# A change to a kernel

A Trainium2 kernel in raw Bass. Each change is traced through the code before it is run; then its result is given, and at the end why.

## The inputs

From the reference program:

~~~python
D_MODEL = 1024
BATCH = 1
SEQ = 512
DEPTH = 2
DEC_BATCH = 8
DEC_SEQ = 16
PAST_LEN = 512
CHUNK = 64
N_MIXERS = 2
N_ATTN_LAYERS = (DEPTH + 1) // 2
N_SSM_LAYERS = DEPTH // 2
N_HEADS = 16
HEAD_DIM = D_MODEL // N_HEADS
N_KV_HEADS = 4
GQ = N_HEADS // N_KV_HEADS
IDX_HEADS = 8
IDX_DIM = 64
TOPK_MAX = 256
QBLOCK = 128
IDX_SCALE = (IDX_HEADS * IDX_DIM) ** -0.5
ATTN_SCALE = HEAD_DIM ** -0.5
ATTN_IN_COLS = N_HEADS * HEAD_DIM + 2 * N_KV_HEADS * HEAD_DIM + IDX_HEADS * IDX_DIM + IDX_DIM + IDX_HEADS
NUM_BUCKETS = 32
MAX_DISTANCE = 128
EXPAND = 2
D_INNER = EXPAND * D_MODEL
SSM_HEAD_DIM = 64
SSM_HEADS = D_INNER // SSM_HEAD_DIM
SSM_GROUPS = 8
HEADS_PER_GROUP = SSM_HEADS // SSM_GROUPS
D_STATE = 128
D_CONV = 4
CONV_DIM = D_INNER + 2 * SSM_GROUPS * D_STATE
SSM_IN_COLS = D_INNER + CONV_DIM + SSM_HEADS
D_FF = 4 * D_MODEL
EPS = 1e-6
kernel_name = 'dsa_mamba2_streaming_hybrid_step'
~~~

The reference program's inputs, by name, type and shape:

~~~text
x_prompt: float32 [1, 512, 1024]
x_sample: float32 [8, 16, 1024]
cache_k: float32 [1, 8, 512, 4, 64]
cache_v: float32 [1, 8, 512, 4, 64]
cache_idx_k: float32 [1, 8, 512, 64]
state_conv: float32 [1, 8, 3, 4096]
state_ssm: float32 [1, 8, 32, 64, 128]
rel_bias: float32 [32, 16]
norm_mix: float32 [2, 1024]
norm_ffn: float32 [2, 1024]
norm_final: float32 [1024]
attn_w_in: float32 [1, 1024, 2120]
attn_w_o: float32 [1, 1024, 1024]
ssm_w_in: float32 [1, 1024, 6176]
ssm_conv_w: float32 [1, 4, 4096]
ssm_conv_b: float32 [1, 4096]
ssm_dt_bias: float32 [1, 32]
ssm_a_log: float32 [1, 32]
ssm_d: float32 [1, 32]
ssm_norm: float32 [1, 2048]
ssm_w_out: float32 [1, 2048, 1024]
mlp_w_up: float32 [2, 1024, 4096]
mlp_w_down: float32 [2, 4096, 1024]
~~~

## The kernel

This version passes the check below. Parts that the changes do not touch are left out, as marked.

~~~python
import math
import numpy as np
import concourse.bass as bass
from concourse import mybir
F32 = mybir.dt.float32
F32R = mybir.dt.float32r
BF16 = mybir.dt.bfloat16
ACT = mybir.ActivationFunctionType
ALU = mybir.AluOpType
P = 128
D = 1024
KC = D // P
SEQ = 512
DB, DS, PAST = 8, 16, 512
T = SEQ + DB * DS
TH = T // 2
NT = T // P
NH, HD, NKV, GQ = 16, 64, 4, 4
IH, ID = 8, 64
# ... lines 20 to 28 left out
NB_, MAXD = 32, 128
DI = 2048
SH, SG, HPG, DSTATE, DCONV = 32, 8, 4, 128, 4
CD = DI + 2 * SG * DSTATE
O_DT = DI + CD
EPS = 1e-6
# ... lines 35 to 37 left out
NREL = 656
# ... lines 39 to 46 left out
def shape_constants():
# ... lines 48 to 59 left out
    sel = np.zeros((P, DS), np.float32)
# ... lines 61 to 69 left out
def build(nc, A, O, S):
    base = [16512]
    top = nc.sbuf_usable_end
    def at(name, shape, dt, offset):
        size = int(np.prod(shape[1:])) * (2 if dt == BF16 else 4)
        assert offset + size <= top, (name, offset + size, top)
        return nc.alloc_sbuf_tensor_at(name, list(shape), dt, offset=offset)
# ... lines 77 to 81 left out
    def sem(name):
        if name not in sems:
            sems[name] = nc.alloc_semaphore(name)
        return sems[name]
    xT = sb("xT", [P, KC, T])
    b1_at = base[0]
    b1H = sb("b1H", [P, KC, T], F32R); b1L = sb("b1L", [P, KC, T], F32R)
    b2_at = base[0]
# ... lines 90 to 92 left out
    WH = sb("WH", [P, 2, KC, P], F32R); WL = sb("WL", [P, 2, KC, P], F32R)
    RS = sb("RS", [P, T])
    sq_at = base[0]
    SQ = sb("SQ", [P, 2, T])
    ACC = sb("ACC", [P, T])
    cst = sb("cst", [P, 648])
    ident, tri, bdtri = cst[:, 0:128], cst[:, 128:256], cst[:, 256:384]
    after, bdafter, blk = cst[:, 384:512], cst[:, 512:640], cst[:, 640:648]
    sel = sb("sel", [P, DS])
# ... lines 102 to 105 left out
    vcol = sb("vcol", [P, 56])
    cw = sb("cw", [P, DCONV, CD // P]); cb_ = sb("cb_", [P, CD // P])
    rs5 = sb("rs5", [P, 3, NT])
    S0 = base[0]
    psum = nc.alloc_psum_tensor("psum", [P, 8, 512], F32)
    def bank(i, n=512, k=1):
        return psum[:, i, 0:n] if k == 1 else psum[:, i:i + k, :].rearrange("p a b -> p (a b)")[:, 0:n]
    def out_all(slot, rows=slice(0, P)):
# ... lines 114 to 118 left out
    w_lo = sem("w_lo")
    mm_done = sem("mm_done")
    out_free = sem("out_free")
    c_in = sem("constants_landed")
    passed = sem("waits_passed")
    x_ready = sem("x_ready"); gx_hi = sem("gx_hi"); gx_lo = sem("gx_lo")
    sq_ready = sem("sq_ready"); acc_done = sem("acc_done")
    rs_step = sem("rs_step")
    class Block:
        def __init__(self, c, v=0):
            self.c, self.v = c, v
            self.slot, self.n, self.use = c % 2, c + 2 * v, c // 2 + v
            self.first = isinstance(v, int) and c + 2 * v < 2
    def settled(eng):
        eng.sem_inc(passed, 1)
    def load_slab(sp, b, src):
        if not b.first:
            sp.wait_ge(w_lo, b.n - 1)
            if not isinstance(b.v, int):
                settled(sp)
        for s, d in src:
            sp.dma_start(d(W[:, b.slot]), s).then_inc(w_landed[b.slot], 16)
    def slab(w, r0, c0, n=P):
        v = w[bass.ds(r0, D), :].rearrange("(k p) c -> p k c", p=P)
        return [(v[:, 4 * i:4 * i + 4, bass.ds(c0, n)], lambda t, i=i: t[:, 4 * i:4 * i + 4, 0:n])
                for i in range(2)]
    def split_hi(act, b, by_four=0):
        act.wait_ge(w_landed[b.slot], 32 * (b.use + 1 + by_four))
        if not b.first:
            act.wait_ge(mm_done, b.n - 1)
        act.activation(WH[:, b.slot], W[:, b.slot], ACT.Copy).then_inc(w_hi, 1)
    def split_lo(dve, b):
# ... lines 151 to 156 stand in the diff
            pe.wait_ge(out_free, b.n - 1)
        for k in range(KC):
            if ready:
                pe.wait_ge(ready[0], ready[1] + k + 1)
            if isinstance(between, list):
# ... lines 162 to 172 stand in the diff
        act.wait_ge(*ready)
        if H is not None:
            act.activation(H[:, d], xT[:, d], ACT.Copy, scale=vcol[:, g + d:g + d + 1]).then_inc(gx_hi, 1)
        if n >= 2:
            act.wait_ge(acc_done, n - 1)
        act.activation(SQ[:, n % 2], xT[:, d], ACT.Square).then_inc(sq_ready, 1)
    def chunk_lo(dve, n, d, g, H, L):
        dve.wait_ge(gx_hi, n + 1)
        dve.scalar_tensor_tensor(L[:, d], xT[:, d], vcol[:, g + d:g + d + 1], H[:, d].bitcast(F32),
                                 ALU.mult, ALU.subtract).then_inc(gx_lo, 1)
    def chunk_pool(pool, n):
        pool.wait_ge(sq_ready, n + 1)
        if n % 8 == 0:
            if n:
                pool.wait_ge(rs_step, 4 * (n // 8))
            pool.tensor_copy(ACC[:], SQ[:, n % 2]).then_inc(acc_done, 1)
        else:
# ... lines 190 to 195 stand in the diff
            last = pe.matmul(psum[:, 4, t:t + 1], ACC[:, t * P:(t + 1) * P], ones[:], start=True, stop=True)
# ... lines 197 to 210 stand in the diff
        dve.tensor_tensor(rs5[:, 1], rs5[:, 1], rs5[:, 2], ALU.mult).then_inc(rs_step, 1)
    def norm_pe_spread(pe, nu):
        pe.wait_ge(rs_step, 4 * nu + 3)
        for t in range(NT):
            last = pe.matmul(psum[:, 5 + t // 4, (t % 4) * P:(t % 4 + 1) * P],
                             rs5[:, 1, t:t + 1].broadcast_to([P, P]), ident, start=True, stop=True)
        last.then_inc(rs_step, 1)
    rs_ready = sem("rs_ready")
    def norm_act_copy(act, nu):
        act.wait_ge(rs_step, 4 * nu + 4)
        act.activation(RS[:, 0:512], bank(5), ACT.Copy).then_inc(rs_ready, 1)
        act.activation(RS[:, 512:T], bank(6, P), ACT.Copy).then_inc(rs_ready, 1)
    x_stage = at("x_stage", [P, NT, D], F32, S0)
    v_stage = at("v_stage", [P, 3, P], F32, S0 + 20480)
    oh_stage = at("oh_stage", [NB_, NREL], F32, S0 + 22016)
    rb_stage = at("rb_stage", [NB_, NH], F32, S0 + 24640)
    tb_stage = at("tb_stage", [NH, NREL], F32, S0 + 24704)
    rep_stage = at("rep_stage", [P, DB, P], F32, b2_at)
    qG = at("qG", [P, KC, T], F32, b2_at)
    qiT = at("qiT", [P, 4, T], F32, b2_at + 20480)
    kT = at("kT", [P, 2, T], F32, b2_at + 30720)
    vT = at("vT", [P, 2, T], F32, b2_at + 35840)
    s1 = [S0]
    def sa(name, shape, dt=F32):
        t = at(name, shape, dt, s1[0])
        s1[0] += (int(np.prod(shape[1:])) * (2 if dt == BF16 else 4) + 31) // 32 * 32
        return t
    OFF = [0, 128, 384, 768]
# ... lines 239 to 260 left out
    wtok = sa("wtok", [P, 4, IH])
# ... lines 262 to 270 left out
    OT = at("OT", [P, 512], F32, g2 - T * 4)
    kvtok = sa("kvtok", [P, NT, 512])
    KP = at("KP", [P, 2, 4, 256], F32, b2_at + 20480)
    VN = at("VN", [DS, 2, 256], F32, b2_at + 35840)
    nmx = sa("nmx", [P, 2, 8])
    sums = sa("sums", [P, 2, 8]); rinv = sa("rinv", [P, 2, 8])
    PRS = at("PRS", [P, 2, KEYS_S], F32, g3)
    kpT = at("kpT", [P, 2, KEYS_S], F32, sq_at)
    kitok = at("kitok", [P, NT, ID], F32, sq_at + 4224)
    qst = at("qst", [P, 2, P], F32, sq_at + 4224 + 1280)
    osm = at("osm", [P, 2, P], F32, sq_at + 4224 + 1280 + 1024)
    def slab_g1(b):
        w = A["attn_w_in"][0]
        if b < B_KI:
            return slab(w, 0, O_QI + P * b)
        if b == B_KI:
            return slab(w, 0, O_KI, ID + IH)
        if b < B_Q:
            return slab(w, 0, O_K + P * (b - B_K))
        c = b - B_Q
        h = 8 * (c // 4) + c % 4
        wv = w.rearrange("(k p) c -> p k c", p=P)
        return [(wv[:, :, h * HD:(h + 1) * HD], lambda t: t[:, :, 0:HD]),
                (wv[:, :, (h + 4) * HD:(h + 5) * HD], lambda t: t[:, :, HD:P])]
    def slab_o(c0):
# ... lines 296 to 311 stand in the diff
    iqs = sem("sample_index_products"); iR = sem("sample_index_weighted")
    isl = sem("sample_index_selected"); isc = sem("sample_index_copied")
    iss = [sem("sample_scores_stored0"), sem("sample_scores_stored1")]
# ... lines 315 to 334 left out
    def add_to_x(dve, b, d):
        dve.wait_ge(mm_done, b.n + 1)
        xd = xT[:, d] if isinstance(d, int) else xT[:, bass.ds(d, 1)].rearrange("p o t -> p (o t)")
        dve.tensor_tensor(halves(xd), out_all(b.slot), halves(xd), ALU.add).then_inc(out_free, 1)
# ... lines 339 to 345 left out
    def mlp_sp(sp, B, layer, stop=None):
# ... lines 347 to 354 left out
    def mlp_pe(pe, B, layer, nu):
        def quarter(q):
            n0 = 32 * layer + 8 * q
# ... lines 358 to 371 left out
    def mlp_act(act, B, layer, nu, g, last):
        def up(b, n, m, first=False):
# ... lines 374 to 376 left out
            act.activation(mlp_t[:, b.slot], mlp_t[:, b.slot], ACT.Square).then_inc(a_sq, 1)
            act.wait_ge(a_sq, n + 1)
            act.activation(at_chunk(b1H, m), mlp_t[:, b.slot], ACT.Copy).then_inc(a_hi, 1)
        def quarter(q):
            n0 = 32 * layer + 8 * q
# ... lines 382 to 403 left out
    def mlp_dve(dve, B, layer, nu, g, last):
        def up(b, n, m, first=False):
            dve.wait_ge(mm_done, b.n + 1)
# ... lines 407 to 415 left out
        def quarter(q):
            n0 = 32 * layer + 8 * q
            if isinstance(q, int) and q == 0:
                split_lo(dve, Block(B + 2))
                norm_dve_recip(dve, nu)
                dve.wait_ge(rs_ready, 2 * nu + 2)
# ... lines 422 to 599 left out
    def ssm_pe_steps(pe, g, u):
        E, L = (g is not None), (u is not None)
# ... lines 602 to 637 left out
    def pe_decays(pe):
        pe.wait_ge(dts_, 18)
        pe.wait_ge(rs_ready, 6)
        pe.wait_ge(newton, 12)
# ... lines 642 to 648 left out
    def conv_evac(dve, g, j):
        b, m, s = Block(B_SSM + j, 3 * g), 4 * g + j, j % 2
        dve.wait_ge(mm_done, b.n + 1)
# ... lines 652 to 660 left out
    def conv_taps(dve, g, j):
# ... lines 662 to 667 left out
        for tap in range(DCONV):
            w = cw[:, tap, bass.ds(c, 1)]
            if tap:
                dve.wait_ge(cvs, 4 * m + tap)
                dve.scalar_tensor_tensor(conv_out[:, s, 0:NCV], raw[:, s, tap:tap + NCV], w, conv_out[:, s, 0:NCV],
                                         ALU.mult, ALU.add).then_inc(cvs, 1)
            else:
                dve.tensor_scalar(conv_out[:, s, 0:NCV], raw[:, s, 0:NCV], w, None, ALU.mult).then_inc(cvs, 1)
    def sample_states(dve, u, p):
        dve.wait_ge(tFS, 2 * u + p + 1)
        dve.wait_ge(exq, 3 * u + 3)
        for b in range(DB):
            c = SEQ + DS * b + DS - 1
            dve.scalar_tensor_tensor(prev[:, p, b], prev[:, p, b], EXp[:, p, c:c + 1], bank(4, 1024, 2)[:, b * P:(b + 1) * P],
                                     ALU.mult, ALU.add).then_inc(fss, 1)
# ... lines 683 to 705 left out
        for dst, f in ((xdt, dt_t), (xddt, ddt)):
# ... lines 707 to 752 left out
    def ssm_group_dve(dve, g, u):
        L = u is not None
# ... lines 755 to 814 left out
    def silu_rows(act, g, j):
        m, s, c = 4 * g + j, j % 2, conv_chunk(g, j)
        dst = (Bc[:], Cc[:], xs[:, 0], xs[:, 1])[j]
# ... lines 818 to 824 left out
        bias = cb_[:, bass.ds(c, 1)]
# ... lines 826 to 854 left out
    def exponents(act, g, halfway):
        act.wait_ge(exq, 3 * g + 3)
        act.wait_ge(acs, 3)
        for h in range(HPG):
            if h == 2:
                halfway()
            for t in range(NT):
                last = act.activation(Wm[:, h, t * P:(t + 1) * P], bc[:, h, t * P:(t + 1) * P], ACT.Relu,
                                      scale=-1.0, bias=acs_t[:, t, bass.ds(4 * g + h, 1)])
# ... lines 864 to 867 left out
    def ssm_group_act(act, g, u):
        L = u is not None
# ... lines 870 to 938 left out
    def ssm_group_pool(pool, g, u):
        L = u is not None
# ... lines 941 to 993 left out
        L, last = u is not None, isinstance(g, int) and g == SG - 1
# ... lines 995 to 1033 left out
    def y_split_act(act, k):
        act.wait_ge((y_ld[k // 4 % 2]), 16 * (k // 8 + 1)) if k < 14 else act.wait_ge(yo, 2 * (k // 2) + k % 2 + 1)
        if k == 0:
            act.wait_ge(mm_done, B_OUT)
        if k == 8:
            act.wait_ge(tY, 16)
        act.activation((b2H if k < 8 else b1H)[:, k % 8], y_chunk(k), ACT.Copy).then_inc(y_hi, 1)
    def y_split_dve(dve, k):
        H, L = (b2H, b2L) if k < 8 else (b1H, b1L)
# ... lines 1043 to 1054 left out
    def final_pe(pe):
# ... lines 1056 to 1062 left out
        pe.wait_ge(acc_done, 39)
# ... lines 1064 to 1067 left out
        pe.wait_ge(sq_ready, 40)
# ... lines 1069 to 1071 left out
        pe.wait_ge(yf, KC)
        for t in range(3):
            y_turn(pe, t, KC - 1).then_inc(yft, 1)
# ... lines 1075 to 1079 left out
    def final_act(act):
        act.wait_ge(fs_acc, 1)
        act.activation(y_sum[:, 0], psum[:, 2, 0:NT], ACT.Copy).then_inc(fs_cp, 1)
        act.wait_ge(fs_sum, 1)
        act.activation(rs5[:, 0], y_sum[:, 1], ACT.Sqrt, scale=1.0 / D, bias=eps[:]).then_inc(fs_rt, 1)
        act.wait_ge(fs_nw, 5)
        for t in (0, 2, 4):
            act.wait_ge(yft, t + 1)
            act.activation(y_tok[:, t], bank(y_banks[t], D, 2), ACT.Copy, scale=rs5[:, 1, t:t + 1]).then_inc(yfa, 1)
    def final_dve(dve):
        dve.wait_ge(fs_sq, 1)
        dve.wait_ge(fs_cp, 1)
        dve.tensor_tensor(y_sum[:, 1], psum[:, 3, 0:NT], y_sum[:, 0], ALU.add).then_inc(fs_sum, 1)
        dve.wait_ge(fs_rt, 1)
        dve.reciprocal(rs5[:, 1], rs5[:, 0]).then_inc(fs_nw, 1)
        dve.wait_ge(fs_nw, 1)
        dve.tensor_tensor(rs5[:, 2], rs5[:, 1], rs5[:, 1], ALU.mult).then_inc(fs_nw, 1)
        dve.wait_ge(fs_nw, 2)
        dve.scalar_tensor_tensor(rs5[:, 2], y_sum[:, 1], D * EPS, rs5[:, 2], ALU.add, ALU.mult).then_inc(fs_nw, 1)
        dve.wait_ge(fs_nw, 3)
        dve.tensor_scalar(rs5[:, 2], rs5[:, 2], -0.5 / D, 1.5, ALU.mult, ALU.add).then_inc(fs_nw, 1)
        dve.wait_ge(fs_nw, 4)
        dve.tensor_tensor(rs5[:, 1], rs5[:, 1], rs5[:, 2], ALU.mult).then_inc(fs_nw, 1)
        dve.wait_ge(fs_nw, 5)
        for t in (1, 3):
            dve.wait_ge(yft, t + 1)
            dve.tensor_scalar(y_tok[:, t], bank(y_banks[t], D, 2), rs5[:, 1, t:t + 1], None, ALU.mult).then_inc(yfd, 1)
    def y_final_chunk(dve, d):
        dve.wait_ge(out_free, B_MLP1 + 56 + d + 1)
        dve.tensor_scalar(y_fin[:, d], xT[:, d], vcol[:, 32 + d:33 + d], None, ALU.mult).then_inc(yf, 1)
    def tail_sp(sp):
# ... lines 1111 to 1118 left out
        sp.dma_start(dtb[:], skew(A["ssm_dt_bias"], 0, [[0, P], [1, SH]])).then_inc(ss_st, 16)
        sp.dma_start(negA[:], skew(A["ssm_a_log"], 0, [[0, P], [1, SH]])).then_inc(ss_st, 16)
# ... lines 1121 to 1174 left out
        for nu in range(1, 3):
# ... lines 1176 to 1199 left out
        multiply(pe, Block(B_DT), b2H, b2L, ready=(gx_lo, 16))
# ... lines 1201 to 1227 left out
    def tail_act(act):
        for d in range(KC):
            split_hi(act, Block(B_O + d + 2), min(4, (d + 2) // 2 + 1))
            chunk_act(act, 1, d, 16, b2H, (out_free, B_O + d + 1))
            if d == 4:
                act.wait_ge(cvt, 1)
                act.activation(conv_old[:].rearrange("p r k -> p (r k)"), bank(4, 768, 2), ACT.Copy).then_inc(cvo, 1)
# ... lines 1235 to 1261 left out
        for d in range(KC):
            split_hi(act, Block(B_OUT + 8 + d + 2), 4)
            chunk_act(act, 3, d, 24, b2H, (out_free, B_OUT + 8 + d + 1))
            if d == 2:
                act.wait_ge(cvr, 1)
                act.activation(conv_tok[:, 0:6].rearrange("p q c -> p (q c)"), bank(4, 768, 2), ACT.Copy)
                act.activation(conv_tok[0:96, 6], bank(4, 1024, 2)[0:96, 768:896], ACT.Copy).then_inc(cnc, 1)
        mlp_act(act, B_MLP1, 1, 3, None, True)
        final_act(act)
    def tail_dve(dve):
# ... lines 1272 to 1276 left out
        dve.wait_ge(mm_done, B_DT + 1)
        split_lo(dve, Block(B_DT + 2))
        dve.tensor_copy(halves(dt_raw[96:P]), out_all(Block(B_DT).slot, slice(96, P))).then_inc(out_free, 1)
# ... lines 1280 to 1296 left out
        split_lo(dve, Block(B_OUT + 4))
        y_sums(dve, u, 1)
        add_to_x(dve, Block(B_OUT + 3), 3)
        split_lo(dve, Block(B_OUT + 5))
        add_to_x(dve, Block(B_OUT + 4), 4)
        split_lo(dve, Block(B_OUT + 6))
# ... lines 1303 to 1305 left out
        split_lo(dve, Block(B_OUT + 7))
# ... lines 1307 to 1309 left out
        for d in (6, 7):
            add_to_x(dve, Block(B_OUT + d), d)
            split_lo(dve, Block(B_OUT + d + 2))
        for d in range(KC):
            add_to_x(dve, Block(B_OUT + 8 + d), d)
            split_lo(dve, Block(B_OUT + 8 + d + 2))
            chunk_lo(dve, 24 + d, d, 24, b2H, b2L)
        mlp_dve(dve, B_MLP1, 1, 3, None, True)
        final_dve(dve)
    with nc.Block() as block:
        @block.sync
# ... lines 1321 to 1346 stand in the diff
                             ).then_inc(bias_in, 16)
            for gj in range(8):
                sp.dma_start(biasS[DS * gj:DS * gj + DS],
# ... lines 1350 to 1357 stand in the diff
            sp.dma_start(S["wi"], wiT[64:72, SEQ:T]).then_inc(wi_out, 16)
            sp.wait_ge(wi_out, 16)
            for par in range(2):
# ... lines 1361 to 1364 left out
            def load_ki(b):
                if b >= 2:
                    sp.wait_ge(it, b - 1)
                for twin in range(2):
                    sp.dma_start(KI[:, b % 2, :, twin], A["cache_idx_k"][0, b].rearrange(
# ... lines 1370 to 1373 left out
            load_slab(sp, Block(7), slab_g1(7))
            load_slab(sp, Block(8), slab_g1(8))
            load_ki(0)
            load_ki(1)
            for n in range(3):
                load_slab(sp, Block(B_Q + n), slab_g1(B_Q + n))
# ... lines 1380 to 1404 left out
            def load_k(b, s):
                sp.dma_start(KP[:, s], A["cache_k"][0][bass.ds(b, 1)].rearrange(
                    "o (q p) h d -> p (o q) (h d)", p=P)).then_inc(kp_in[s], 16)
            def load_v(b, s):
                sp.dma_start(VP[:, s], A["cache_v"][0][bass.ds(b, 1)].rearrange(
# ... lines 1410 to 1421 left out
                    load_v(2 * i + s, s)
            tail_sp(sp)
        @block.gpsimd
# ... lines 1425 to 1436 stand in the diff
                pool.wait_ge(iqs, b + 1)
                pool.tensor_copy(kiP[:, PAST:KEYS_S], kiT[:, bass.ds(SEQ + DS * b, DS)]).then_inc(ip, 1)
                pool.tensor_copy(qist[:], qiT[:, :, bass.ds(SEQ + DS * b, DS)]).then_inc(ip, 1)
            pool.wait_ge(bias_in, 272)
            pool.wait_ge(w_lo, B_O + 2)
            pool.wait_ge(mk0, 5)
            for u, (a, t, j, gp) in enumerate(UNITS):
# ... lines 1444 to 1448 left out
                if far:
                    pool.tensor_tensor(BM[:, u % 4, 0:far], maskP[:, OFF[t]:OFF[t] + far],
                                       cfar[:, h:h + 1].broadcast_to([P, far]), ALU.add)
                pool.tensor_tensor(BM[:, u % 4, far:n], maskP[:, OFF[t] + far:OFF[t] + n],
                                   biasP[:, h, 256 - n + far:256], ALU.add).then_inc(bm, 1)
# ... lines 1454 to 1457 left out
            with pool.Fori(0, DB) as b:
                pool.wait_ge(qk, NU + 2 * b)
                pool.tensor_copy(kpT[:, :, PAST:KEYS_S], kT[:, :, bass.ds(SEQ + DS * b, DS)]).then_inc(skq, 1)
                for gp in range(2):
                    r = slice(64 * gp, 64 * gp + 64)
# ... lines 1463 to 1471 left out
            tail_pool(pool)
        @block.tensor
        def _(pe):
# ... lines 1475 to 1508 stand in the diff
                for n in range(n0, n1):
                    t, h = n // IH + 1, n % IH
                    if n >= 3:
                        pe.wait_ge(ir, n - 2)
                    r = slice(64 * (h % 2), 64 * (h % 2) + 64)
                    pe.matmul(psum[:, 4 + n % 3, 0:P * (t + 1)], qiT[r, h // 2, t * P:(t + 1) * P],
                              kiT[r, 0:P * (t + 1)], start=True, stop=True).then_inc(iq, 1)
            for s in range(2):
# ... lines 1517 to 1523 stand in the diff
                for q in range(4):
                    last = pe.transpose(psum[:, 4, q * P:(q + 1) * P], KI[:, s, q].rearrange("p n d -> p (n d)"), ident)
                last.then_inc(it, 1)
            def index_sample(b):
# ... lines 1528 to 1532 left out
                for par in range(2):
                    r = slice(64 * par, 64 * par + 64)
# ... lines 1535 to 1537 left out
            def sum_heads(b):
                pe.wait_ge(iR, b + 2)
                pe.matmul(psum[0:DS, 7, 0:512], sel[:], Rs[:, 0:512], start=True, stop=True)
                pe.matmul(psum[0:DS, 6, 32:32 + DS], sel[:], Rs[:, 512:KEYS_S], start=True, stop=True).then_inc(isl, 1)
            def q_pair(i, first=False):
# ... lines 1543 to 1546 left out
                for s in range(2):
                    multiply(pe, Block(B_Q + s, i), b1H, b1L, between=lambda: mid(s))
# ... lines 1549 to 1600 left out
            pe.wait_ge(ident_rdy, 4)
# ... lines 1602 to 1634 left out
            def turn_probs(b, a):
# ... lines 1636 to 1644 left out
                pe.transpose(psum[0:DS, 7, 256:384], PRS[:, a, PAST:KEYS_S], ident).then_inc(tp, 1)
# ... lines 1646 to 1689 left out
            sample_stream(DB - 1, 1, DB // 2 - 1, True)
            pe.wait_ge(otl, NU // 8 + DB)
            tail_pe(pe)
        @block.scalar
# ... lines 1694 to 1706 stand in the diff
            def index_relu(n):
                t = n // IH + 1
                act.wait_ge(iq, n + 1)
                if n >= 2:
# ... lines 1711 to 1717 left out
            def copy_ki(b):
                act.wait_ge(it, b + 1)
                act.wait_ge(iqs, b + 1)
                act.activation(kiP[:, 0:PAST], bank(4), ACT.Copy).then_inc(ik, 1)
            def copy_scores(i, s):
                act.wait_ge(isl, 2 * i + s + 2)
                act.wait_ge(iss[s], 16 * i + 16)
                act.activation(selo[:, s, 0:512], psum[0:DS, 7, 0:512], ACT.Copy).then_inc(isc, 1)
                act.activation(selo[:, s, 512:KEYS_S], psum[0:DS, 6, 32:32 + DS], ACT.Copy).then_inc(isc, 1)
# ... lines 1727 to 1740 left out
            for t in range(1, NT, 2):
                act.wait_ge(kvt, t + 1)
                act.wait_ge(kve, t)
                act.activation(kvtok[:, t], bank(4 + t % 2), ACT.Copy).then_inc(kve, 1)
            def exp(u):
# ... lines 1746 to 1749 left out
                act.activation(PR[:, u % 4, 0:n], PR[:, u % 4, 0:n], ACT.Exp, scale=-1.0, bias=nmx[:, u // 8 % 2, u % 8:u % 8 + 1],
                               accum_out=sums[:, u // 8 % 2, u % 8:u % 8 + 1]).then_inc(ex, 1)
            def copy_turned(u):
# ... lines 1753 to 1757 left out
                act.activation(PT[:, u // 2 % 2, 0:t + 1, gp],
                               bank(4 + u % 2, P * (t + 1)).rearrange("p (t q) -> p t q", q=P), ACT.Copy).then_inc(pte, 1)
            def copy_spread(w):
                act.wait_ge(rsp, w + 1)
                wait(act, otl, w)
                act.activation(OT[:], bank(7), ACT.Copy).then_inc(rbc, 1)
            def heads_hi(w):
                a, t = TILES[w]
                act.wait_ge(oe, w + 1)
                act.activation(b1H[:, 4 * a:4 * a + 4, t * P:(t + 1) * P],
                               OT[:].rearrange("p (j q) -> p j q", j=4), ACT.Copy).then_inc(oth, 1)
# ... lines 1769 to 1777 left out
            def sample_keys(b):
                act.wait_ge(skt, 2 * b + 1)
                act.wait_ge(qk, NU + 2 * b)
                act.activation(kpT[:, 0, 0:PAST], bank(4 if g_is_first(b) else 6), ACT.Copy).then_inc(ske, 1)
            def sample_exp(b):
                for a in range(2):
                    act.wait_ge(ttr, NU + 2 * b + a + 1)
                    act.activation(PRS[:, a], PRS[:, a], ACT.Exp, scale=-1.0, bias=nmx[:, 0, a:a + 1],
                                   accum_out=sums[:, 0, a:a + 1]).then_inc(ex, 1)
            def sample_heads(b):
                act.wait_ge(ot, b + 2)
                for gp in range(2):
                    r = slice(64 * gp, 64 * gp + 64)
                    act.activation(b1H[r, :, bass.ds(SEQ + DS * b, DS)].rearrange("p (a j) i -> p a j i", a=2),
                                   bank(5, 256)[r].rearrange("p (a g j i) -> p a g j i", a=2, g=2, i=DS)[:, :, gp],
                                   ACT.Copy).then_inc(oth, 1)
# ... lines 1794 to 1799 left out
                sample_exp(b + 1)
                sample_heads(b)
            sample_heads(DB - 1)
            tail_act(act)
# ... lines 1804 to 1823 stand in the diff
                    return dve.tensor_tensor(halves(dst), out_all(b.slot, rows), halves(RS[rows]), ALU.mult)
                return dve.scalar_tensor_tensor(halves(dst), out_all(b.slot, rows), scale, halves(RS[rows]),
                                                ALU.mult, ALU.mult)
            for n in range(7):
                b = Block(n)
                dve.wait_ge(mm_done, n + 1)
                if n < B_KI:
                    scaled(b, qiT[:, n]).then_inc(out_free, 1)
                elif n == B_KI:
                    scaled(b, kiT[0:64], None, slice(0, 64)).then_inc(ki_ev, 1)
# ... lines 1834 to 1843 stand in the diff
                dve.wait_ge(ir, n + 1)
                if h == 0:
                    dve.tensor_scalar(SC[:, o:o + m], relu_[:, n % 2, 0:m], wtok[:, t, 0:1], None, ALU.mult).then_inc(isum, 1)
                else:
                    dve.wait_ge(isum, n)
                    dve.scalar_tensor_tensor(SC[:, o:o + m], relu_[:, n % 2, 0:m], wtok[:, t, h:h + 1],
                                             SC[:, o:o + m], ALU.mult, ALU.add).then_inc(isum, 1)
            for n in range(NIU):
                if n in (10, 22):
                    b = B_V + n // 22
                    dve.wait_ge(mm_done, b + 1)
                    scaled(Block(b), vT[:, b - B_V]).then_inc(out_free, 1)
                    split_lo(dve, Block(b + 2))
# ... lines 1857 to 1879 left out
            with dve.Fori(0, 4) as i:
                for s in range(2):
                    b = Block(B_Q + s, i)
                    top_round(4 * i + 2 * s)
                    dve.wait_ge(mm_done, b.n + 1)
# ... lines 1885 to 1888 left out
            def make_mask(q):
# ... lines 1890 to 1892 left out
                dst = maskP[:, OFF[q + 1]:OFF[q + 1] + m] if q < 3 else maskS[:]
                if q:
                    dve.wait_ge(mk, 7 * q)
                dve.tensor_scalar(gt[:, 0:m], sc, thr, 0.0, ALU.is_gt, ALU.add, accum_out=c).then_inc(mk, 1)
                dve.wait_ge(mk, 7 * q + 1)
                dve.tensor_scalar(need, c, -1.0, float(KTOP[q]), ALU.mult, ALU.add).then_inc(mk, 1)
                dve.tensor_scalar(eq[:, 0:m], sc, thr, None, ALU.is_equal).then_inc(mk, 1)
                dve.wait_ge(mk, 7 * q + 3)
                dve.tensor_tensor_scan(ceq[:, 0:m], ones[:].broadcast_to([P, m]), eq[:, 0:m], 0.0,
                                       ALU.mult, ALU.add).then_inc(mk, 1)
# ... lines 1903 to 1905 left out
                dve.tensor_tensor(gt[:, 0:m], gt[:, 0:m], eq[:, 0:m], ALU.add).then_inc(mk, 1)
                dve.wait_ge(mk, 7 * q + 6)
                dve.tensor_scalar(dst, gt[:, 0:m], -1.0, -NEG, ALU.add, ALU.mult).then_inc(mk, 1)
# ... lines 1909 to 1928 left out
            def maxed(u):
# ... lines 1930 to 1934 left out
                dve.tensor_tensor_reduce(PR[:, u % 4, 0:n], psum[:, u % 4, 0:n], BM[:, u % 4, 0:n], -1.0, -LOWEST,
                                         ALU.add, ALU.min, accum_out=nmx[:, u // 8 % 2, u % 8:u % 8 + 1]).then_inc(ttr, 1)
# ... lines 1937 to 1973 left out
            def sample_max(b):
                for a in range(2):
# ... lines 1976 to 1978 left out
                    dve.tensor_tensor_reduce(PRS[:, a], bank(2 * a, KEYS_S, 2), biasS[:, a], -1.0, -LOWEST,
                                             ALU.add, ALU.min, accum_out=nmx[:, 0, a:a + 1]).then_inc(ttr, 1)
# ... lines 1981 to 2029 left out
def kernel(**inputs):
# ... lines 2031 to 2036 left out
    A = {n: nc.dram_tensor(n, a.shape, F32, kind="ExternalInput").ap() for n, a in arrays.items()}
    O = {n: nc.dram_tensor(n, s, F32, kind="ExternalOutput").ap() for n, s in _OUTS}
    S = {n: nc.dram_tensor("scratch_" + n, s, F32, kind="Internal").ap() for n, s in _SCRATCH}
# ... lines 2040 to 2042 left out
~~~

## The check

Each version is built for the chip and then run in the instruction-level simulator with its race detector on. The run must end, and the outputs must be finite and agree with the reference within bounds. A version can fail by a data race, a semaphore race, a deadlock, NaN or inf, wrong values, a read of memory that it has not written, or a refusal by the build. The simulator fills memory that was never written with NaN and refuses most reads of bytes that still belong to an earlier tile. The race detector takes semaphore waits and drains, with what follows from them, as order. Queue order serves between TensorE's matmuls and transposes, except in the row-tile case below; on another engine it does not order a compute instruction's write after an earlier compute instruction's read, whatever the distance. It also counts as data races, when nothing orders them, two engines on one PSUM bank and 32-partition quadrant, reads included; two matmuls from different row tiles of one tiling mode into one bank and quadrant; and two Pool instructions in which different Q7 cores both read or both write the same 16 partitions, the cores being counted from each operand's start partition. A wait on an engine's compute instruction covers its earlier compute instructions. Most reads of SBUF or PSUM bytes last written under another tensor's name are refused, padding included.

## Change 1, to the kernel above

~~~diff
--- before.py
+++ after.py
@@ -151,6 +151,13 @@
         dve.wait_ge(w_hi, b.n + 1)
         dve.tensor_tensor(WL[:, b.slot], W[:, b.slot], WH[:, b.slot].bitcast(F32),
                           ALU.subtract).then_inc(w_lo, 1)
+    def chunk_products(pe, b, RH, RL, k, n, m=P):
+        for i, (w, r) in enumerate(((WH, RH), (WH, RL), (WL, RH))):
+            for h in range(2):
+                last = pe.matmul(psum[0:m, 2 * b.slot + h, 0:TH], w[:, b.slot, k, 0:m],
+                                 r[:, k, h * TH:(h + 1) * TH],
+                                 start=(n == 0 and i == 0), stop=(n == KC - 1 and i == 2))
+        return last
     def multiply(pe, b, RH, RL, m=P, ready=None, between=None):
         pe.wait_ge(w_lo, b.n + 1)
         if not b.first:
@@ -162,11 +169,7 @@
                 between[k]()
             elif between and k == 4:
                 between()
-            for i, (w, r) in enumerate(((WH, RH), (WH, RL), (WL, RH))):
-                for h in range(2):
-                    last = pe.matmul(psum[0:m, 2 * b.slot + h, 0:TH], w[:, b.slot, k, 0:m],
-                                     r[:, k, h * TH:(h + 1) * TH],
-                                     start=(k == 0 and i == 0), stop=(k == KC - 1 and i == 2))
+            last = chunk_products(pe, b, RH, RL, k, k, m)
         last.then_inc(mm_done, 1)
     def chunk_act(act, nu, d, g, H, ready):
         n = 8 * nu + d
@@ -190,6 +193,9 @@
             pool.wait_ge(acc_done, n)
             pool.tensor_tensor(ACC[:], ACC[:], SQ[:, n % 2], ALU.add).then_inc(acc_done, 1)
     newton = sem("newton_step")
+    sum5 = at("sum5", [P, NT], F32, b2_at + 4096)
+    def sum_squares(nu):
+        return psum[:, 4, 0:NT] if nu else sum5[:]
     def norm_pe_sum(pe, nu):
         pe.wait_ge(acc_done, 8 * (nu + 1))
         for t in range(NT):
@@ -197,14 +203,14 @@
         last.then_inc(rs_step, 1)
     def norm_act_sqrt(act, nu):
         act.wait_ge(rs_step, 4 * nu + 1)
-        act.activation(rs5[:, 0], psum[:, 4, 0:NT], ACT.Sqrt, scale=1.0 / D, bias=eps[:]).then_inc(rs_step, 1)
+        act.activation(rs5[:, 0], sum_squares(nu), ACT.Sqrt, scale=1.0 / D, bias=eps[:]).then_inc(rs_step, 1)
     def norm_dve_recip(dve, nu):
         dve.wait_ge(rs_step, 4 * nu + 2)
         dve.reciprocal(rs5[:, 1], rs5[:, 0]).then_inc(newton, 1)
         dve.wait_ge(newton, 4 * nu + 1)
         dve.tensor_tensor(rs5[:, 2], rs5[:, 1], rs5[:, 1], ALU.mult).then_inc(newton, 1)
         dve.wait_ge(newton, 4 * nu + 2)
-        dve.scalar_tensor_tensor(rs5[:, 2], psum[:, 4, 0:NT], D * EPS, rs5[:, 2], ALU.add, ALU.mult).then_inc(newton, 1)
+        dve.scalar_tensor_tensor(rs5[:, 2], sum_squares(nu), D * EPS, rs5[:, 2], ALU.add, ALU.mult).then_inc(newton, 1)
         dve.wait_ge(newton, 4 * nu + 3)
         dve.tensor_scalar(rs5[:, 2], rs5[:, 2], -0.5 / D, 1.5, ALU.mult, ALU.add).then_inc(newton, 1)
         dve.wait_ge(newton, 4 * nu + 4)
@@ -296,16 +302,16 @@
         wv = A["attn_w_o"][0].rearrange("(a g j d) c -> a g d j c", a=2, g=2, j=4)
         return [(wv[a, g, :, :, bass.ds(c0, P)], lambda t, a=a, g=g: t[64 * g:64 * g + 64, 4 * a:4 * a + 4])
                 for a in range(2) for g in range(2)]
-    x_in = sem("x_landed")
+    x_in = [sem("x_columns_landed%d" % i) for i in range(4)]
+    first_in = sem("identity_and_norm_landed")
     ident_rdy = sem("constants_made")
-    v_turn = sem("vectors_turned"); v_rdy = sem("vectors_ready")
+    v_turn = sem("vectors_and_bias_table_turned"); v_rdy = sem("vectors_and_bias_table_ready")
     x_turn = sem("x_turned")
-    tb_mm = sem("bias_table_made"); tb_sb = sem("bias_table_copied"); tb_out = sem("bias_table_stored")
+    tb_out = sem("bias_table_stored")
     bias_in = sem("bias_landed")
     rep_in = sem("rep_landed")
     ki_ev = sem("ki_rows_scaled"); ki_dup = sem("ki_doubled")
     wi_out = sem("wi_stored"); wi_col = sem("wi_columns_landed")
-    wt_turn = sem("wi_turned"); wt_rdy = sem("wi_ready")
     iq = sem("index_products"); ir = sem("index_relu"); isum = sem("index_sums")
     ki_in = [sem("cached_ki_landed0"), sem("cached_ki_landed1")]
     it = sem("cached_ki_turned"); ik = sem("cached_ki_copied"); ip = sem("index_new_copied")
@@ -1321,26 +1327,30 @@
         def _(sp):
             sp.sem_inc(iss[0], 16)
             sp.sem_inc(iss[1], 16)
-            sp.dma_start(cst[:], A["c_cst"]).then_inc(c_in, 16)
-            sp.dma_start(sel[:], A["c_sel"]).then_inc(c_in, 16)
-            sp.dma_start(x_stage[:, 0:4], A["x_prompt"][0].rearrange("(t p) d -> p t d", p=P)).then_inc(x_in, 16)
-            sp.dma_start(x_stage[:, 4], A["x_sample"].rearrange("b i d -> (b i) d")).then_inc(x_in, 16)
-            for r0, name in ((0, "norm_mix"), (16, "norm_ffn"), (32, "norm_final"), (40, "ssm_norm")):
+            sp.dma_start(cst[:, 0:P], A["c_cst"][:, 0:P]).then_inc(first_in, 16)
+            sp.dma_start(v_stage[0:16, 0], A["norm_mix"].rearrange("l (r c) -> (l r) c", c=P)).then_inc(first_in, 16)
+            load_slab(sp, Block(0), slab_g1(0))
+            load_slab(sp, Block(1), slab_g1(1))
+            sp.dma_start(oh_stage[:], A["c_onehot"]).then_inc(c_in, 16)
+            sp.dma_start(rb_stage[:], A["rel_bias"]).then_inc(c_in, 16)
+            for r0, name in ((16, "norm_ffn"), (32, "norm_final"), (40, "ssm_norm")):
                 v = A[name].rearrange("(r c) -> r c", c=P) if name == "norm_final" else \
                     A[name].rearrange("l (r c) -> (l r) c", c=P)
                 sp.dma_start(v_stage[r0:r0 + v.shape[0], 0], v).then_inc(c_in, 16)
             sp.dma_start(v_stage[:, 1], A["ssm_conv_w"][0].rearrange("t (r c) -> (t r) c", c=P)).then_inc(c_in, 16)
             sp.dma_start(v_stage[0:32, 2], A["ssm_conv_b"].rearrange("l (r c) -> (l r) c", c=P)).then_inc(c_in, 16)
-            sp.dma_start(oh_stage[:], A["c_onehot"]).then_inc(c_in, 16)
-            sp.dma_start(rb_stage[:], A["rel_bias"]).then_inc(c_in, 16)
-            load_slab(sp, Block(0), slab_g1(0))
-            load_slab(sp, Block(1), slab_g1(1))
+            sp.dma_start(cst[:, P:648], A["c_cst"][:, P:648]).then_inc(c_in, 16)
+            sp.dma_start(sel[:], A["c_sel"]).then_inc(c_in, 16)
             sp.dma_start(rep_stage[:], A["c_rep"].rearrange("p (b r) -> p b r", b=DB)).then_inc(rep_in, 16)
-            sp.wait_ge(tb_sb, 1)
+            load_slab(sp, Block(2), slab_g1(2))
+            load_slab(sp, Block(3), slab_g1(3))
+            sp.wait_ge(v_rdy, 5)
             sp.dma_start(S["bias"], tb_stage[:].unsqueeze(1).broadcast_to([NH, DS, NREL])).then_inc(tb_out, 16)
+            for b in range(4, 7):
+                load_slab(sp, Block(b), slab_g1(b))
             sp.wait_ge(tb_out, 16)
             sp.wait_ge(x_turn, 8)
-            sp.wait_ge(v_turn, 3)
+            sp.wait_ge(rs_step, 1)
             bt = S["bias"]
             for p0 in range(0, P, DS):
                 sp.dma_start(biasP[p0:p0 + DS], skew(bt, -REL0 - P - p0, [[NREL - 1, DS], [DS * NREL, NH], [1, 256]])
@@ -1350,8 +1360,6 @@
                              skew(bt, gj * DS * NREL + DS - 1,
                                   [[NREL - 1, DS], [8 * DS * NREL, 2], [1, KEYS_S]])).then_inc(bias_in, 16)
             sp.dma_start(cfar[:], skew(A["rel_bias"], (NB_ // 2 - 1) * NH, [[0, P], [1, NH]])).then_inc(bias_in, 16)
-            for b in range(2, 7):
-                load_slab(sp, Block(b), slab_g1(b))
             sp.wait_ge(out_free, 5)
             sp.wait_ge(ki_ev, 1)
             sp.dma_start(kiT[64:128], kiT[0:64]).then_inc(ki_dup, 16)
@@ -1425,12 +1433,11 @@
         def _(pool):
             pool.memset(ones[:], 1.0).then_inc(ident_rdy, 1)
             pool.memset(eps[:], EPS).then_inc(ident_rdy, 1)
-            pool.wait_ge(c_in, 160)
+            pool.wait_ge(first_in, 32)
             pool.tensor_copy(identb[:], ident).then_inc(ident_rdy, 1)
             pool.wait_ge(rep_in, 16)
             pool.tensor_copy(rep[:], rep_stage[:]).then_inc(ident_rdy, 1)
-            for d in range(KC):
-                chunk_pool(pool, d)
+            pool.sem_inc(acc_done, 8)
             pool.wait_ge(out_free, 5)
             pool.wait_ge(ki_dup, 16)
             with pool.Fori(0, DB) as b:
@@ -1475,34 +1482,61 @@
             pe.sem_inc(iqs, 1)
             pe.sem_inc(ot, 1)
             pe.sem_inc(isl, 1)
-            pe.wait_ge(c_in, 160)
-            for n, (rows, col) in enumerate(((56, 0), (P, 64), (32, 192))):
-                pe.transpose(psum[:, 4, col:col + rows], v_stage[0:rows, n], ident[0:rows, 0:rows]).then_inc(v_turn, 1)
-            pe.matmul(psum[0:NH, 6, 0:512], rb_stage[:], oh_stage[:, 0:512], start=True, stop=True)
-            pe.matmul(psum[0:NH, 7, 0:NREL - 512], rb_stage[:], oh_stage[:, 512:NREL],
-                      start=True, stop=True).then_inc(tb_mm, 1)
-            pe.wait_ge(x_in, 32)
-            for d in range(KC):
+            pe.wait_ge(first_in, 32)
+            pe.transpose(psum[:, 3, 0:16], v_stage[0:16, 0], ident[0:16, 0:16]).then_inc(v_turn, 1)
+            def turn_x(d):
+                if d % 2 == 0:
+                    pe.wait_ge(x_in[d // 2], 32)
                 if d >= 2:
                     pe.wait_ge(x_ready, d - 1)
                 for t in range(NT):
-                    last = pe.transpose(psum[:, 2 * (d % 2) + t // 4, (t % 4) * P:(t % 4 + 1) * P],
+                    last = pe.transpose(psum[:, 4 + 2 * (d % 2) + t // 4, (t % 4) * P:(t % 4 + 1) * P],
                                         x_stage[:, t, d * P:(d + 1) * P], ident)
                 last.then_inc(x_turn, 1)
+            def first_products(s, k):
+                if k == 0:
+                    pe.wait_ge(w_lo, s + 1)
+                pe.wait_ge(gx_lo, k + 1)
+                last = chunk_products(pe, Block(s), b1H, b1L, k, k)
+                if k == KC - 1:
+                    last.then_inc(mm_done, 1)
+            for d in range(4):
+                turn_x(d)
+            pe.wait_ge(c_in, 144)
+            pe.matmul(psum[0:NH, 0, 0:512], rb_stage[:], oh_stage[:, 0:512], start=True, stop=True)
+            pe.matmul(psum[0:NH, 1, 0:NREL - 512], rb_stage[:], oh_stage[:, 512:NREL],
+                      start=True, stop=True).then_inc(v_turn, 1)
+            for n, (rows, col) in enumerate(((56, 0), (P, 64), (32, 192))):
+                pe.transpose(psum[:, 2, col:col + rows], v_stage[0:rows, n], ident[0:rows, 0:rows]).then_inc(v_turn, 1)
+            pe.wait_ge(v_rdy, 5)
+            first_products(0, 0)
+            turn_x(4)
+            first_products(0, 1)
+            first_products(1, 0)
+            turn_x(5)
+            first_products(0, 2)
+            first_products(1, 1)
+            turn_x(6)
+            first_products(0, 3)
+            first_products(1, 2)
+            turn_x(7)
+            first_products(0, 4)
+            first_products(1, 3)
+            first_products(0, 5)
+            first_products(0, 6)
+            first_products(1, 4)
             pe.wait_ge(x_ready, 8)
-            multiply(pe, Block(0), b1H, b1L, ready=(gx_lo, 0))
+            norm_pe_spread(pe, 0)
+            first_products(0, 7)
+            for k in range(5, KC):
+                first_products(1, k)
             pe.wait_ge(ident_rdy, 1)
-            pe.wait_ge(v_rdy, 3)
-            norm_pe_sum(pe, 0)
-            multiply(pe, Block(1), b1H, b1L)
-            pe.wait_ge(tb_sb, 1)
-            norm_pe_spread(pe, 0)
             for b in range(2, 7):
                 multiply(pe, Block(b), b1H, b1L, ID + IH if b == B_KI else P)
             pe.wait_ge(out_free, 5)
             for t in range(4):
                 last = pe.transpose(psum[:, 7, 8 * t:8 * t + 8], wiT[64:72, t * P:(t + 1) * P], ident[64:72, 64:72])
-            last.then_inc(wt_turn, 1)
+            last.then_inc(x_turn, 1)
             pe.wait_ge(ki_dup, 16)
             pe.wait_ge(rs_ready, 2)
             def index_units(n0, n1):
@@ -1517,7 +1551,7 @@
                 multiply(pe, Block(B_V + s), b1H, b1L,
                          between=[(lambda k=8 * s + k: index_units(3 * k // 2, 3 * (k + 1) // 2)) for k in range(KC)])
             pe.wait_ge(ir, NIU)
-            pe.wait_ge(wt_rdy, 1)
+            pe.wait_ge(x_ready, 9)
             def turn_ki(i, s):
                 pe.wait_ge(ki_in[s], 32 * i + 32)
                 pe.wait_ge(ik, 2 * i + s + 1)
@@ -1694,13 +1728,40 @@
         def _(act):
             act.sem_inc(isc, 2)
             act.sem_inc(ik, 1)
+            for i in range(4):
+                c = slice(256 * i, 256 * i + 256)
+                act.dma_start(x_stage[:, 0:4, c], A["x_prompt"][0].rearrange("(t p) d -> p t d", p=P)[:, :, c]
+                              ).then_inc(x_in[i], 16)
+                act.dma_start(x_stage[:, 4, c], A["x_sample"].rearrange("b i d -> (b i) d")[:, c]).then_inc(x_in[i], 16)
+            def x_hi(d):
+                act.wait_ge(x_ready, d + 1)
+                act.activation(b1H[:, d], xT[:, d], ACT.Copy, scale=vcol[:, d:d + 1]).then_inc(gx_hi, 1)
+            def x_squares(t):
+                if t == 0:
+                    for i in range(4):
+                        act.wait_ge(x_in[i], 32)
+                else:
+                    act.wait_ge(sq_ready, t)
+                act.activation(SQ[:].rearrange("p a t -> p (a t)")[:, 0:D], x_stage[:, t], ACT.Square,
+                               accum_out=sum5[:, t:t + 1]).then_inc(sq_ready, 1)
+            act.wait_ge(v_rdy, 1)
+            x_hi(0)
             split_hi(act, Block(0))
+            x_hi(1)
             split_hi(act, Block(1))
-            act.wait_ge(v_rdy, 3)
+            x_hi(2)
+            act.wait_ge(v_turn, 2)
+            act.activation(tb_stage[:], psum[0:NH, 0:2, :].rearrange("p a b -> p (a b)")[:, 0:NREL], ACT.Copy).then_inc(v_rdy, 1)
+            for t in range(NT):
+                if t < 4:
+                    x_hi(t + 3)
+                x_squares(t)
             act.wait_ge(ident_rdy, 2)
-            for d in range(KC):
-                chunk_act(act, 0, d, 0, b1H, (x_ready, d + 1))
+            act.wait_ge(sq_ready, NT)
+            act.sem_inc(rs_step, 1)
             norm_act_sqrt(act, 0)
+            x_hi(7)
+            act.sem_inc(sq_ready, 3)
             norm_act_copy(act, 0)
             for b in range(2, 9):
                 split_hi(act, Block(b))
@@ -1804,20 +1865,29 @@
         @block.vector
         def _(dve):
             dve.sem_inc(iR, 1)
+            dve.wait_ge(v_turn, 1)
+            dve.tensor_copy(vcol[:, 0:16], psum[:, 3, 0:16]).then_inc(v_rdy, 1)
+            def take_x(d):
+                dve.wait_ge(x_turn, d + 1)
+                dve.tensor_copy(xT[:, d], bank(4 + 2 * (d % 2), T, 2)).then_inc(x_ready, 1)
+            take_x(0)
+            take_x(1)
+            chunk_lo(dve, 0, 0, 0, b1H, b1L)
+            take_x(2)
             split_lo(dve, Block(0))
+            chunk_lo(dve, 1, 1, 0, b1H, b1L)
+            take_x(3)
+            dve.wait_ge(v_turn, 5)
+            for dst, n0, w in ((vcol[:, 16:56], 16, 40), (cw[:].rearrange("p t r -> p (t r)"), 64, P), (cb_[:], 192, 32)):
+                dve.tensor_copy(dst, psum[:, 2, n0:n0 + w]).then_inc(v_rdy, 1)
             split_lo(dve, Block(1))
-            for n, (dst, n0, w) in enumerate(((vcol[:], 0, 56), (cw[:].rearrange("p t r -> p (t r)"), 64, P), (cb_[:], 192, 32))):
-                dve.wait_ge(v_turn, 3)
-                dve.tensor_copy(dst, psum[:, 4, n0:n0 + w]).then_inc(v_rdy, 1)
-            dve.wait_ge(tb_mm, 1)
-            dve.tensor_copy(tb_stage[:], psum[0:NH, 6:8, :].rearrange("p a b -> p (a b)")[:, 0:NREL]).then_inc(tb_sb, 1)
-            for d in range(KC):
-                dve.wait_ge(x_turn, d + 1)
-                dve.tensor_copy(xT[:, d], bank(2 * (d % 2), T, 2)).then_inc(x_ready, 1)
-                if d:
-                    chunk_lo(dve, d - 1, d - 1, 0, b1H, b1L)
+            chunk_lo(dve, 2, 2, 0, b1H, b1L)
+            for d in range(4, KC):
+                take_x(d)
+                chunk_lo(dve, d - 1, d - 1, 0, b1H, b1L)
+            norm_dve_recip(dve, 0)
             chunk_lo(dve, 7, 7, 0, b1H, b1L)
-            norm_dve_recip(dve, 0)
+            split_lo(dve, Block(2))
             dve.wait_ge(rs_ready, 2)
             def scaled(b, dst, scale=None, rows=slice(0, P)):
                 if scale is None:
@@ -1834,10 +1904,11 @@
                     scaled(b, wiT[64:72], IDX_SCALE, slice(64, 72)).then_inc(out_free, 1)
                 else:
                     scaled(b, kT[:, n - B_K]).then_inc(out_free, 1)
-                split_lo(dve, Block(n + 2))
-            dve.wait_ge(wt_turn, 1)
-            dve.tensor_copy(wtok[:].rearrange("p t h -> p (t h)"), psum[:, 7, 0:32]).then_inc(wt_rdy, 1)
-            dve.wait_ge(wt_rdy, 1)
+                if n:
+                    split_lo(dve, Block(n + 2))
+            dve.wait_ge(x_turn, 9)
+            dve.tensor_copy(wtok[:].rearrange("p t h -> p (t h)"), psum[:, 7, 0:32]).then_inc(x_ready, 1)
+            dve.wait_ge(x_ready, 9)
             def index_sum(n):
                 t, h = n // IH + 1, n % IH
                 o, m = SPAN[t - 1]
~~~

### Trace

1. Hunks in order.
   - `chunk_products` is factored out of `multiply`.
   - `sum5` is placed at `b2_at + 4096`; `sum_squares(nu)` picks it for nu = 0.
   - `x_in` becomes four semaphores; `first_in` is new; `tb_mm`, `tb_sb`, `wt_turn`, `wt_rdy` go.
   - SP: split `cst` load, x loads removed, slabs 2..6 issued earlier, waits now `v_rdy` 5 and `rs_step` 1.
   - Pool: `first_in` 32; eight `chunk_pool` calls become `sem_inc(acc_done, 8)`.
   - PE: x turned in banks 4..7, table in 0..1, vectors in 2 and 3, blocks 0 and 1 multiplied chunk by chunk.
   - ACT: x DMAs, `x_hi`, `x_squares`, the table copy. DVE: reordered takes, splits and lows; `x_turn`/`x_ready` 9 replace the wi pair.

2. `chunk_products`: `multiply` passes k as both k and n, so the start flag falls at k = 0, i = 0 and the stop flag at k = 7, i = 2, as before. `first_products` does the same with slots 0 and 1, banks 0/1 and 2/3. The two open groups are in different banks. The skill page on PSUM confines a first matmul's clear to its own bank, so interleaving them loses no partial sum.

3. `c_in` count: onehot, rel_bias, three norms, conv w, conv b, cst rest, sel make 9 × 16 = 144, matching PE's wait. `first_in`: two DMAs, 32. `x_in[i]`: two DMAs, 32; columns 256i..256i+255 hold chunks 2i and 2i+1, and `turn_x` waits at even d. Each wait is for the full count.

4. Vectors. `norm_mix` fills rows 0..15, transposed to bank 3; DVE copies 16 columns and `v_rdy` is 1. `act.wait_ge(v_rdy, 1)` precedes ACT's own increment, and DVE's other three need `v_turn` 5, so only the first copy can meet it. `v_turn` runs 1 (bank 3), 2 (table), 3, 4, 5 (bank 2). Rows 16+16+8+16 = 56, and `vcol[:, 16:56]` takes 40 columns from 16. `v_rdy` totals 1+1+3 = 5, so a wait for 5 needs every one.

5. Banks. ACT reads 0 and 1 after `v_turn` 2 while PE writes only bank 2; product writes to 0..3 come after `pe.wait_ge(v_rdy, 5)`. `turn_x(d)` uses 4,5 or 6,7 and waits `x_ready` d−1, so d = 4 waits for `take_x(2)` on the same pair. The spread writes 5 and 6 after `x_ready` 8. The wi transposes use bank 7, whose last reader, `take_x(7)`, lies before that wait; ACT's RS copies read 5 and 6 only. No two engines meet in a bank here.

6. Can the new interleaving jam?
   - PE turns 0..3 needing `x_ready` up to 2, then waits `v_rdy` 5. ACT reaches the table copy after `x_hi(2)`, which needs `x_ready` 3; DVE's `take_x(2)` follows only `chunk_lo` 0, which needs `gx_hi` 1.
   - Middle: `turn_x(6)` needs `x_ready` 5. DVE does `take_x(4)` after `chunk_lo` 2, needing `gx_hi` 3, already issued. Products (0,4) need `gx_lo` 5, given after `take_x(5)`, whose turn precedes them.
   - End: (0,6) needs `chunk_lo` 6, which needs `x_hi(6)`, issued at t = 3. The spread waits `rs_step` 3: ACT's sqrt follows square 4, and DVE's reciprocal follows `take_x(7)`. Only then come `x_hi(7)`, `chunk_lo` 7 and (0,7). The order is acyclic.

7. Slabs. Load 2 waits `w_lo` 1, load 3 `w_lo` 2; the latter follows `v_turn` 5, whose DMAs were issued earlier. `split_lo(Block(2))` needs `w_hi` 3, whose split waits `mm_done` 1; (0,7) needs only `chunk_lo` 7, placed before it. In the loop n = 0 skips a split, n = 1 splits 3, n = 6 splits 8. Load 6 waits `w_lo` 5, given at n = 2, before anything SP still owes. That path runs through.

8. The norm. `x_squares` writes 1024 of SQ's 1280 flat elements and `sum5[:, t]`, each trip waiting for the one before. Token t·128+p sits on partition p, column t, as the matmul sum did. ACT waits `sq_ready` 5, then `rs_step` becomes 1; sqrt makes 2, DVE 3, PE 4. DVE reads `sum5` after 2, so the bytes are written and ordered. `rep_stage` is 8 × 128 × 4 = 4096 bytes, so `sum5` starts just past it.

9. Totals for later norms: `sq_ready` 5+3 = 8, `acc_done` 8, `gx_hi` 8, `rs_ready` 2, `newton` still from DVE. Chunk n = 8 waits `acc_done` 7 and `sq_ready` 9, both still right; ACC is first written by the copy at n = 8. `eps` has its `ident_rdy` 2 and `ones` a PE wait of 1.

10. Does SP overwrite live staging? Bias loads follow `x_turn` 8 (PE reads), `rs_step` 1 (ACT squares), `v_rdy` 5 (v, onehot, table) and `tb_out` 16. Those cover every reader of the stages.

11. What went with the moved block? Slabs 4..6 now precede `wait_ge(tb_out, 16)`, so that wait no longer stands between the table store's read of `tb_stage` and DVE's `kiT` and `wiT` writes. The lines placing `kiT` and `wiT` are left out; an overlap with S0+24704..27328 would need another order, but nothing printed shows an overlap.

12. What went with `chunk_pool`? Pool's read of `rep_stage` used to reach DVE through `acc_done`. `qG` overwrites those bytes in the query blocks. Pool's `ip` increments follow the rep copy in its queue, and a wait on them covers it. The body of `mid` is left out, so where PE takes that wait before the first query block's last chunk is not shown. `qiT` starts 20480 bytes up and `kT` 30720, clear of it.

13. Weighing: counts, banks, order and values close on printed lines. The riskiest new access is ACT's read of `x_stage` for the squares against the bias loads, closed by `sp.wait_ge(rs_step, 1)`. The orderings doubted in steps 11 and 12 rest on unseen lines; a lost one would show as a data race. The forecast is a pass, with a data race as the chief alternative.

Verdict before the run: it passes the check (chance of passing: 68 in 100).

### Result

The version failed with a data race.

~~~text
RaceCondition: Single-core race (core 0)
WRITE(qG_78) without proper synchronization with prior op READ(rep_stage_77) which is Pool instruction #8, but this WRITE is only synchronized with Pool instructions through #6.
Prior Instruction I-1006 :  PL TensorCopy wait:S[rep_landed]>=16 out=[dt.bfloat16@rep_63_set:[[1024, 128], [1, 1024]]] in=[dt.float32@rep_stage_77_set:[[1024, 128], [1, 1024]]]  update:S[constants_made]++1
Current Instruction I-11466 : DVE TensorScalarPtr out=[dt.float32@qG_78_set:R[DVE_tmp_11464][[5120, 128], [1, 640]]] in=[dt.float32@psum_set+1024:[[4096, 128], [512, 2], [1, 320]], 0.125, dt.float32@RS_57_set:[[640, 128], [1, 640]]] op0=AluOpType.mult reverse0=False op1=AluOpType.mult reverse1=False apply_transpose=False is_tensor_scalar_addr=False is_scalar_tensor_tensor=True is_tensor_tensor_scan=False negate_second_output=False  update:S[out_free]++1
~~~

## Trying a fix

Step 12 found the lost order: Pool's read of `rep_stage_77` (Pool instruction #8) against DVE's write of `qG_78`, synchronized only through #6. That copy's `constants_made` update is `ident_rdy` 4; requiring it before PE's block 2 orders every later `mm_done` and thus every `qG` write.

~~~diff
--- before.py
+++ after.py
@@ -1531,5 +1531,5 @@
             for k in range(5, KC):
                 first_products(1, k)
-            pe.wait_ge(ident_rdy, 1)
+            pe.wait_ge(ident_rdy, 4)
             for b in range(2, 7):
                 multiply(pe, Block(b), b1H, b1L, ID + IH if b == B_KI else P)
~~~

Pool's four increments of `ident_rdy` make 4 the full count, and DVE waits on `mm_done` before each `qG` write, so the read is ordered ahead. Pool needs only `first_in` 32 and `rep_in` 16, whose DMAs need nothing from block 2, so no cycle forms. No count or space changes. A second fault in the left-out later phases, hidden by the early stop, remains the chief risk. Chance of passing: 85 in 100.

The patched version passed the check.

The run confirms that `pe.wait_ge(ident_rdy, 4)` orders the `rep` copy before the `qG` writes and that no second fault appears in the simulator; the patched version was not run on a chip. The patch cures the fault and keeps the change. It also holds blocks 2 to 6 behind Pool's two copies, which their products do not read; a DVE wait for `ident_rdy` 4 just before `with dve.Fori(0, 4) as i:`, not run here, would order the `qG` writes without that. The line that writes `qG` is left out of the print; that it follows `dve.wait_ge(mm_done, b.n + 1)` is inferred, and the pass agrees with it.

## Why change 1 failed

In the passing kernel, `chunk_pool` stood behind the `rep` copy on Pool. Its `acc_done` reached PE through `pe.wait_ge(acc_done, 8 * (nu + 1))`, then DVE through PE's increments. The change replaces those calls with `pool.sem_inc(acc_done, 8)` and drops `norm_pe_sum(pe, 0)`.

The deciding rule is the check's: a write needs an order, from semaphore waits or drains and what follows from them, after an earlier read of the same bytes on another engine. The Trainium skill's architecture page also calls unsynced concurrent access a real hazard. A chip would lose `rep` values if the copy were that late; whether it would be is not run.

The trace in hindsight. Step 12 leaned on "Pool's `ip` increments follow the rep copy in its queue, and a wait on them covers it" without a printed wait placed before the first query write. The message shows that no such wait ordered the reported write. Step 13 is therefore false where it says that "counts, banks, order and values close on printed lines": this order did not close, and the step still forecast a pass.

The early printed waits on `ident_rdy` were only PE's 1 and ACT's 2, and the one printed wait of 4 stands further down, below `q_pair`. Step 9 accepted the early waits for `ones` and `eps` and never asked which wait still covered increments 3 and 4.

The other suspicion, step 11's race of `kiT` or `wiT` with the read of `tb_stage`, did not come true: the patched version has the same slab order and passed. The counts in steps 3, 4 and 9 recount correctly.

To carry over. When a change removes an engine's work or a wait on it, list the earlier reads and writes on that engine that the removed increments or wait had covered. For each of them that a later access on another engine conflicts with, name an order that remains and lies before that access: a wait that counts the increment of the earlier instruction or, where that is a compute instruction, of a later compute instruction or a later drain on its engine, or a chain of these.
